# A change to a kernel

A Trainium2 kernel in Tile. Each change is traced through the code before it is run; then its result is given, and at the end why.

## The inputs

From the reference program:

~~~python
D_MODEL = 1024
BATCH = 1
SEQ = 1024
DEPTH = 1
DEC_BATCH = 1
DEC_SEQ = 64
PAST_LEN = 512
CHUNK = 64
HEAD_DIM = 64
D_MIX = D_MODEL
FOX_HEADS = 8
FOX_W = FOX_HEADS * HEAD_DIM
POOL_GROUPS = 4
POOL_W = D_MIX // 4
POOL_GC = POOL_W // POOL_GROUPS
POOL_WINDOWS = (2, 4, 8, 16)
POOL_STATE = max(POOL_WINDOWS) - 1
MEM_HEADS = 4
MEM_W = MEM_HEADS * HEAD_DIM
MEM_TOKENS = 256
QBLK = 128
EPS = 1e-6
NEG = -1e30
SCALE = HEAD_DIM ** -0.5
IN_SIZES = (FOX_W, FOX_W, FOX_W, FOX_W, FOX_HEADS, POOL_W, POOL_W, MEM_W, MEM_W)
IN_SPLITS = tuple(int(i) for i in np.cumsum(IN_SIZES)[:-1])
D_IN = int(sum(IN_SIZES))
kernel_name = "hymba_fox_pool_mem_stream_step"
_drawn_inputs = setup_inputs
def setup_inputs(seed: int = 0) -> dict:
    key = jax.random.key(seed)
    ks = jax.random.split(key, 20)
    nrm = jax.random.normal
    f32 = jnp.float32
    return {
        "x_prompt": nrm(ks[0], (BATCH, SEQ, D_MODEL), f32),
        "x_sample": nrm(ks[1], (DEC_BATCH, DEC_SEQ, D_MODEL), f32),
        "mem_prompt": nrm(ks[2], (BATCH, MEM_TOKENS, D_MODEL), f32),
        "cache_fox_k": nrm(ks[3], (DEPTH, DEC_BATCH, PAST_LEN, FOX_HEADS, HEAD_DIM), f32),
        "cache_fox_v": nrm(ks[4], (DEPTH, DEC_BATCH, PAST_LEN, FOX_HEADS, HEAD_DIM), f32),
        "cache_fox_logf": jax.nn.log_sigmoid(3.0 + nrm(ks[5], (DEPTH, DEC_BATCH, PAST_LEN, FOX_HEADS), f32)),
        "cache_mem_k": nrm(ks[6], (DEPTH, DEC_BATCH, MEM_TOKENS, MEM_HEADS, HEAD_DIM), f32),
        "cache_mem_v": nrm(ks[7], (DEPTH, DEC_BATCH, MEM_TOKENS, MEM_HEADS, HEAD_DIM), f32),
        "state_pool": nrm(ks[8], (DEPTH, DEC_BATCH, POOL_STATE, POOL_W), f32),
        "g_norm": 1.0 + 0.02 * nrm(ks[9], (DEPTH, D_MODEL), f32),
        "w_in": nrm(ks[10], (DEPTH, D_MODEL, D_IN), f32) * D_MODEL ** -0.5,
        "b_f": jax.random.uniform(ks[11], (DEPTH, FOX_HEADS), f32, 1.0, 5.0),
        "w_pool": nrm(ks[12], (DEPTH, POOL_GROUPS, POOL_GC, POOL_GC), f32) * POOL_GC ** -0.5,
        "pool_scale": 0.5 + 0.1 * nrm(ks[13], (DEPTH, POOL_W), f32),
        "g_mem": 1.0 + 0.02 * nrm(ks[14], (DEPTH, D_MODEL), f32),
        "w_mem_kv": nrm(ks[15], (DEPTH, D_MODEL, 2 * MEM_W), f32) * D_MODEL ** -0.5,
        "w_out": nrm(ks[16], (DEPTH, D_MIX, D_MODEL), f32) * D_MIX ** -0.5,
        "g_final": 1.0 + 0.02 * nrm(ks[17], (D_MODEL,), f32),
    }
def setup_inputs(seed=0):
    import zlib
    import numpy as np
    out = dict(_drawn_inputs(seed))
    spreads = {}
    factors = {'cache_fox_logf': 5.678,
     'state_pool': 5.649,
     'g_norm': 2.824,
     'g_mem': 2.884,
     'g_final': 2.862}
    for name, (base, spread) in spreads.items():
        noise = np.random.default_rng([zlib.crc32(name.encode()), seed]).standard_normal(out[name].shape)
        drawn = base * np.exp(spread * noise) if base else spread * noise
        out[name] = __import__('jax').numpy.asarray(drawn.astype(out[name].dtype))
    for name, factor in factors.items():
        out[name] = (out[name] * factor).astype(out[name].dtype)
    return out
~~~

## The kernel

This version passes the check below. Parts that the changes do not touch are left out, as marked.

~~~python
from contextlib import ExitStack
import concourse.bass as bass
import concourse.tile as tile
from concourse import mybir
from concourse._compat import with_exitstack
F32 = mybir.dt.float32
F32R = mybir.dt.float32r
BF16 = mybir.dt.bfloat16
AF = mybir.ActivationFunctionType
ALU = mybir.AluOpType
AX = mybir.AxisListType
P = 128
D = 1024
KT = 8
NPR = 1024
NSA = 64
NT = NPR + NSA
PAST = 512
HD = 64
MEM = 256
EPS = 1e-6
SCALE = HD ** -0.5
BIG = 3.0e38
MARGIN = 0.4
HB = 1
WARM = 10
CH = [(0, 256), (256, 512), (768, 320)]
LAST = (2, 1, 0)
NQ = NT + NSA
TQ, TK, TGF, TU, TGP, TQM, TGM = 0, 4, 8, 12, 14, 16, 18
class Op:
    __slots__ = (
        "eng", "fn", "args", "kw", "dur", "lat", "port", "mode", "table", "succ", "npred", "ready",
        "level", "seq", "start", "end", "bytes", "rank", "ways",
    )
class Planner:
    ENG = ("tensor", "vector", "scalar", "gpsimd", "sync")
    OUTS = ("out", "accum_out")
    def __init__(self, nc, tc):
        self.nc, self.tc = nc, tc
        self.ops = []
        self.acc = {}
        self.slots = {}
        self.alloc = {}
        self.users = {}
        self.home = {}
        self.free = {e: 0.0 for e in self.ENG}
        self.lock = {"vector": 0.0, "gpsimd": 0.0}
        self.mode = self.table = None
        self.dma = [0.0] * 16
        for e in self.ENG:
            setattr(self, e, _Eng(self, e))
    def tile(self, pool, shape, dtype, tag=None, name=None, bufs=None):
        kw = {} if bufs is None else {"bufs": bufs}
        t = pool.tile(shape, dtype, tag=tag or name, name=name, **kw)
        self.home[t.tensor.name] = pool.name
        key = (pool.name, tag or name)
        n = pool.bufs if bufs is None else bufs
        ring = self.slots.setdefault(key, [])
        ring.append(t.tensor.name)
        if len(ring) > n:
            self.alloc[t.tensor.name] = ring[-n - 1]
        return t
    @staticmethod
    def box(ap):
        t = ap.tensor
        if bass.MemoryType.PSUM in str(ap.space):
            return t.name, 0, P, 0, 1 << 30
        row = 1
        for d in list(t.shape)[1:]:
            row *= d
        lo = hi = ap.offset
        for step, n in ap.ap:
            hi += step * (n - 1)
        p0, p1 = lo // row, hi // row
        if p0 == p1:
            return t.name, p0, p0, lo % row, hi % row
        hf = lo % row + sum(s * (n - 1) for s, n in ap.ap if s < row)
        return t.name, p0, p1, lo % row, min(hf, row - 1)
    def add(self, eng, fn, args, kw):
        op = Op()
        op.eng, op.fn, op.args, op.kw = eng, fn, args, kw
        op.seq, op.succ, op.npred, op.ready, op.level = len(self.ops), [], 0, 0.0, 0.0
        op.mode = op.table = op.start = op.bytes = None
        op.port = False
        aps = [(i == 0, a) for i, a in enumerate(args)] + [(k in self.OUTS, a) for k, a in kw.items()]
        aps = [(w, a) for w, a in aps if hasattr(a, "tensor")]
        writes = [a for w, a in aps if w]
        reads = [a for w, a in aps if not w]
        self.cost(op, writes, reads)
        homes = {self.home.get(a.tensor.name) for a in writes + reads}
        into = {self.home.get(a.tensor.name) for a in writes}
        urgent = into & {"ps", "pt", "po"} if eng == "tensor" else "pp" in homes or "wp" in into
        op.rank = -1 if urgent else 0
        preds = set()
        for w, a in aps:
            name, p0, p1, f0, f1 = self.box(a)
            hist = self.acc.setdefault(name, [])
            keep = []
            for h in hist:
                hw, q0, q1, g0, g1, o = h
                hit = q0 <= p1 and p0 <= q1 and g0 <= f1 and f0 <= g1
                if hit and (w or hw) and o is not op:
                    preds.add(o)
                if not (w and hit and p0 <= q0 and q1 <= p1 and f0 <= g0 and g1 <= f1) or o is op:
                    keep.append(h)
            keep.append((w, p0, p1, f0, f1, op))
            self.acc[name] = keep
            self.users.setdefault(name, []).append(op)
        for o in preds:
            self.link(o, op)
        self.ops.append(op)
        return op
    @staticmethod
    def link(o, op):
        if o.start is not None:
            op.ready = max(op.ready, o.end + o.lat)
        elif op not in o.succ:
            o.succ.append(op)
            op.npred += 1
    def cost(self, op, writes, reads):
        size = lambda a: a.free_size()
        sb = lambda a: bass.MemoryType.PSUM not in str(a.space) and bass.MemoryType.DRAM not in str(a.space)
        n = size(writes[0]) if writes else 1
        e, fn = op.eng, op.fn
        op.lat = 0.10
        if e == "tensor":
# ... lines 128 to 132 left out
            f32 = lhs.dtype == F32
            if fn == "transpose" or op.kw.get("is_transpose"):
                op.dur = max(0.108 * cols / 128, 0.00085 * n)
            elif f32:
                op.dur = 2 * max(0.108 * cols / 128, 0.0009 * n)
            else:
                op.dur = max(0.108, 0.008 + 0.000435 * n)
            op.lat = 0.25
        elif fn == "dma_start":
            run = min(a.ap[-1][1] if a.ap[-1][0] == 1 else 1 for a in (writes[0], reads[0]))
            total = 1
            for d in writes[0].shape:
                total *= d
            slow = [next((c for _, c in a.ap if c > 1), 1) for a in (writes[0], reads[0])]
            op.ways = max(k for k in range(1, 17) if not any(c % k for c in slow))
            op.dur = 0.5
            op.bytes = total / run / op.ways * (0.009 + 4 * run / 27300)
            op.lat = 4.0 + op.bytes
        elif e == "vector":
            if fn in ("tensor_tensor_reduce", "tensor_reduce"):
                n = size(reads[0])
            one = fn in ("tensor_scalar", "tensor_copy")
            fast = one and all(sb(a) for a in writes + reads)
            op.dur = 0.2 + 0.00054 * n if fast else 0.15 + 0.00104 * n
            if "accum_out" in op.kw:
                op.dur += 0.08
            wide = [a for a in reads if a.free_size() > 1 or n == 1]
            op.port = fast and n > 8 or sum(sb(a) for a in wide) > 1
        elif e == "scalar":
# ... lines 162 to 171 left out
    def flush(self, margin):
# ... lines 173 to 183 left out
        for op in reversed(ops):
            op.level = max([s.level for s in op.succ], default=0.0) + op.dur + op.lat
        waiting = {e: [o for o in ops if o.eng == e and not o.npred] for e in self.ENG}
        lock = self.lock
        done = []
        while len(done) < len(ops):
# ... lines 190 to 220 left out
            for s in op.succ:
                same = s.eng == e and op.bytes is None
                gap = 0.0 if same else op.lat
                if s.eng == "tensor" and not same:
                    gap += margin
                s.ready = max(s.ready, op.end + gap)
                s.npred -= 1
                if s.npred == 0:
                    waiting[s.eng].append(s)
        done.sort(key=lambda o: o.start)
        with self.tc.manual_schedule():
# ... lines 232 to 234 left out
class _Eng:
    def __init__(self, plan, eng):
        self._plan, self._eng = plan, eng
    def __getattr__(self, fn):
        return lambda *a, **k: self._plan.add(self._eng, fn, a, k)
class _Pool:
    def __init__(self, plan, pool):
        self._plan, self._pool = plan, pool
    def tile(self, shape, dtype, tag=None, name=None, bufs=None):
        return self._plan.tile(self._pool, shape, dtype, tag, name, bufs)
# ... lines 245 to 251 left out
):
    nc = Planner(tc.nc, tc)
    PSUM = bass.MemoryType.PSUM
    def pool(name, bufs, space=None, to=ctx):
        kw = {} if space is None else {"space": space}
        return _Pool(nc, to.enter_context(tc.tile_pool(name=name, bufs=bufs, **kw)))
    cp = pool("cp", 1)
    dram = pool("dram", 1, bass.MemoryType.DRAM)
    pp, ps, pt, po = (pool(n, 2, PSUM) for n in ("pp", "ps", "pt", "po"))
    big = pool("big", 1)
    wp = pool("wp", 2)
    rp = pool("rp", 5)
    uid = [0]
    done = set()
    def nm(s):
        uid[0] += 1
        return f"{s}_{uid[0]}"
    def pst():
        return ps.tile([P, 512], F32, tag="s", name=nm("s"))
    def ptt():
        return pt.tile([P, 512], F32, tag="pt", name=nm("pt"))
    def ppt():
        return pp.tile([P, 512], F32, tag="pp", name=nm("pp"))
    def row(name):
        return rp.tile([P, 512], F32, tag="row", name=nm(name))
    def otile():
        return po.tile([P, 512], F32, tag="o", name=nm("o"))
    def mm(out, lhsT, rhs, start, stop):
        nc.tensor.matmul(out, lhsT=lhsT, rhs=rhs, start=start, stop=stop)
    def half(par):
        return slice(64 * par, 64 * par + 64), slice(64 - 64 * par, 128 - 64 * par)
    qd = [dram.tile([4 * HD, 2, NQ], F32, name=f"qd{j}") for j in range(6)]
    kd = [dram.tile([4 * HD, NT + PAST], F32, name=f"kd{j}") for j in range(4)]
    md = [dram.tile([4 * HD, 2 * MEM], F32, name=f"md{j}") for j in range(2)]
    gated = [
        [dram.tile([r, n], F32, name=f"gated{r}_{t0}") for t0, n in CH] for r in (768, 256)
    ]
    catd = [dram.tile([D, 256 if c < 4 else NSA], F32, name=f"catd{c}") for c in range(5)]
    rsd = dram.tile([5, 24, P], F32, name="rsd")
    gpd = dram.tile([160, P], F32, name="gpd")
    gsd = dram.tile([40, P], F32, name="gsd")
    st = ExitStack()
    sp = pool("sp", 1, to=st)
    def cload(name, src, shp, eng=None, pool=cp):
        t = pool.tile(shp, F32, name=name)
        if eng is not None:
            eng.dma_start(t, src)
        return t
    gn_s = cload("gn_s", gn, [P, KT], nc.scalar, pool=sp)
    gm_s = cload("gm_s", None, [P, KT], pool=sp)
    ident = cload("ident", ident_d, [P, P])
    bf_s = cload("bf_s", None, [P, 8], pool=sp)
# ... lines 304 to 308 left out
    ones1 = cp.tile([P, 1], F32, name="ones1")
    nc.vector.memset(ones1, 1.0)
    onesm = sp.tile([P, P], F32, name="onesm")
    nc.vector.memset(onesm, 1.0)
    zt = sp.tile([P, 9, 8], F32, name="zt")
    nc.vector.memset(zt, 0.0)
    zall = sp.tile([P, 25, 8], F32, name="zall")
    nc.gpsimd.memset(zall, 0.0)
    lfs = zall[:, 20:25, :]
    rcol = cp.tile([P, 12], F32, name="rcol")
    wm = sp.tile([P, 512], BF16, name="wm")
    nc.vector.memset(wm, 0.0)
    warm = otile()
    for _ in range(WARM):
        mm(warm, wm[:, :P], wm, True, True)
    sq0 = sp.tile([P, 1], F32, name="sq0")
    nc.scalar.activation(sq0, ones1, AF.Sqrt)
    def xset(s):
        return [
            big.tile([P, KT, n], F32R, tag=f"x{s}{c}", name=f"x{s}{c}")
            for c, (_, n) in enumerate(CH)
        ]
    xhi = xset("h")
    xlo = xset("l")
    def quarter_ms(out, ss):
        nc.vector.tensor_scalar(out, ss, 0.25 / D, 0.25 * EPS, op0=ALU.mult, op1=ALU.add)
    def rsqrt(out, ms, pool):
        m, n = ms.shape
        t = pool.tile([P, 4], F32, tag="rsb", name=nm("rt"))[:m, :n]
        nc.scalar.activation(t, ms, AF.Sqrt)
        nc.vector.reciprocal(out, t)
        if n == 1:
            nc.vector.scalar_tensor_tensor(out, out, ms, t, op0=ALU.mult, op1=ALU.add)
        else:
            nc.vector.tensor_tensor(out, out, ms, op=ALU.mult)
            nc.vector.tensor_tensor(out, out, t, op=ALU.add)
        nc.vector.reciprocal(out, out)
    WC = 1056
    def split_w(raw, n, a, eng=None, pool=None):
        hi = (pool or wp).tile([P, WC], F32R, tag="whi", name=nm("whi"))
        lo = (pool or wp).tile([P, WC], F32R, tag="wlo", name=nm("wlo"))
        nc.scalar.copy(hi[:, :n], raw[:, :n])
        step = n if eng else 512
        for c in range(0, n, step):
            e = slice(c, c + step)
            (eng or nc.gpsimd).tensor_tensor(lo[:, e], raw[:, e], hi[:, e], op=ALU.subtract)
        v = lambda t: t[:, :n].rearrange("p (a b) -> p a b", a=a)
        return v(hi), v(lo)
    def nat(pool):
        return pool.tile([P, D], F32, tag="nat", name=nm("nat"), bufs=3)
    def load_w(src, a, b, eng=None, pool=None, rpool=None):
        raw = nat(rpool) if rpool else wp.tile([P, D], F32, tag="wr", name=nm("wr"), bufs=1)
        nc.sync.dma_start(raw[:, : a * b].rearrange("p (a b) -> p a b", a=a), src)
        return split_w(raw, a * b, a, eng, pool)
    def load_v(g, a, wpool_, rpool, steps=(4,), hi_eng=None, lo_eng=None):
        gw = 264 if g == 0 else 256
        raw = rpool.tile([P, WC], F32, tag="wr", name=nm("wr"), bufs=3)[:, : 4 * gw]
        hi = wpool_.tile([P, WC], F32R, tag="whi", name=nm("whi"))[:, : 4 * gw]
        lo = wpool_.tile([P, WC], F32R, tag="wlo", name=nm("wlo"))[:, : 4 * gw]
# ... lines 368 to 380 left out
    def mm3(acc, trip, n):
        for i, (l, r) in enumerate(trip):
            mm(acc, l, r, i == 0, i == n - 1)
    def split_g(raw, g_s, n, hi, lo, ks=range(KT)):
        for k in ks:
            nc.scalar.activation(hi(k), raw[:, k, :n], AF.Copy, scale=g_s[:, k : k + 1])
            nc.vector.scalar_tensor_tensor(
                lo(k), raw[:, k, :n], g_s[:, k : k + 1], hi(k), op0=ALU.mult, op1=ALU.subtract
            )
    def rstd(pool, src, n, col):
        nt = (n + P - 1) // P
        ss = pool.tile([P, 4], F32, tag="ss4", name=nm("ss4"))
# ... lines 393 to 405 left out
        ms = pool.tile([P, 4], F32, tag="rsa", name=nm("ms"))[:, :nt]
# ... lines 407 to 409 left out
    def vacc():
        vt_n[0] += 1
        return (ppt, pst, ppt, pst, otile, ptt, pst)[vt_n[0] % 7]()
# ... lines 413 to 453 left out
    rb = cp.tile([P, NT], F32, name="rb")
    def bcast(dst, cols):
        acc = pst()
        n = 0
        for col, m in cols:
            nc.tensor.transpose(
                acc[:, n : n + m], rcol[:m, col : col + 1].to_broadcast([m, P]), ident[:m, :m]
            )
            n += m
        nc.vector.tensor_copy(dst, acc[:, :n])
    def f_chain1(fp):
        z = zt.rearrange("p a b -> p (a b)")
        t = {}
        for nme in ("az", "e", "l", "mn", "r"):
            t[nme] = fp.tile([P, 72], F32, tag="fc" + nme, name=nm("fc"), bufs=1)
# ... lines 469 to 486 left out
        tall = fp.tile([P, 25, 8], F32, tag="tall", name="tall", bufs=1)
# ... lines 488 to 497 left out
    def f_chain2(tall):
        gps = pst()
        f = lambda t: t.rearrange("p a b -> p (a b)")
        mm(gps[:, :200], onesm, f(tall), True, False)
        mm(gps[:, :200], tri, f(zall), False, True)
        return gps
# ... lines 504 to 510 left out
        gt = ptt()
# ... lines 512 to 521 left out
    def proj_chunk(w, evac, ci):
        wh, wl = w
        t0, n = CH[ci]
        acc = ppt()
        trip = []
        for k in range(KT):
            xh, xl = xhi[ci][:, k, :], xlo[ci][:, k, :]
            trip += [(wh[:, k, :], xh), (wh[:, k, :], xl), (wl[:, k, :], xh)]
        mm3(acc[:, :n], trip, 24)
        evac(acc, ci, t0, n)
    wq = {}
    def get_w(tidx):
        if tidx not in wq:
            wq[tidx] = load_w(wt[tidx], KT, P)
        return wq[tidx]
    def proj(tidx, evac):
        w = get_w(tidx)
        for ci in range(3):
            proj_chunk(w, evac, ci)
            next(side[0], None)
    side = [iter(())]
    def proj2(t1, e1, t2, e2):
        we = [(get_w(t), e) for t, e in ((t1, e1), (t2, e2))]
        for ci in LAST:
            for w, e in we:
                proj_chunk(w, e, ci)
    def halves():
        return rp.tile([P, 2, NQ], F32R, tag="hl", name=nm("hl"), bufs=HB)
    def split(hl, src, c0, n):
        hi, lo = hl[:, 0, c0 : c0 + n], hl[:, 1, c0 : c0 + n]
        nc.scalar.copy(hi, src)
        nc.gpsimd.tensor_tensor(lo, src, hi, op=ALU.subtract)
    def q_tile(j):
        hl = halves()
        def f(acc, ci, t0, n):
            t = row("qr")
            nc.vector.scalar_tensor_tensor(
                t[:, :n], acc[:, :n], SCALE, rb[:, t0 : t0 + n], op0=ALU.mult, op1=ALU.mult
            )
            if ci == 2:
                nc.vector.tensor_copy(t[:, n : n + NSA], t[:, n - NSA : n])
            for a, b, c in ((0, 512, 0), (512, NPR, P), (NPR, NQ, -512)):
                a, b = max(a, t0), min(b, t0 + n + (NSA if ci == 2 else 0))
                if a < b:
                    split(hl, t[:, a - t0 : b - t0], a + c, b - a)
            if ci == 2:
                for r in range(4):
                    nc.sync.dma_start(qd[j][r * HD : r * HD + HD], hl[r // 2 :: 2].bitcast(F32))
        return f
    def store_k(dst, hl, c0, n):
        for r in range(4):
            nc.sync.dma_start(
                dst[r * HD : r * HD + HD, c0 : c0 + n], hl[r // 2 :: 2, r % 2, :n].bitcast(F32)
            )
    def small_halves():
        return sp.tile([P, 2, 512], F32R, tag="hm", name=nm("hm"), bufs=2)
    def cache_k(dst, src, j, c0, n):
        raw = sp.tile([P, 512], F32, tag="ck", name=nm("ck"))
        nc.sync.dma_start(raw[:, :n], src[j * P : j * P + P, :])
        hl = small_halves()
        split(hl, raw[:, :n], 0, n)
        store_k(dst[j], hl, c0, n)
    def k_tile(j):
        hl = halves()
        def f(acc, ci, t0, n):
            t = row("kr")
            nc.vector.tensor_tensor(t[:, :n], acc[:, :n], rb[:, t0 : t0 + n], op=ALU.mult)
            nc.sync.dma_start(kT_o[j * P : j * P + P, t0 : t0 + n], t[:, :n])
            split(hl, t[:, :n], t0, n)
            if ci == 2:
                store_k(kd[j][:, :], hl[:, :, :NPR], 0, NPR)
                store_k(kd[j][:, :], hl[:, :, NPR:], NPR + PAST, NSA)
        return f
    def gate_tile(r0):
        def f(acc, ci, t0, n):
            t = row("gr")
            nc.vector.tensor_tensor(t[:, :n], acc[:, :n], rb[:, t0 : t0 + n], op=ALU.mult)
            th = row("gt")
            nc.scalar.activation(th[:, :n], t[:, :n], AF.Tanh, scale=0.5)
            nc.vector.scalar_tensor_tensor(
                t[:, :n], th[:, :n], 1.0, t[:, :n], op0=ALU.add, op1=ALU.mult
            )
            g, r = divmod(r0, 768)
            nc.sync.dma_start(gated[g][ci][r : r + P, :n], t[:, :n])
        return f
    with st:
        xp = pool("xp", 2, to=st)
        xTr = xT.rearrange("(k p) t -> p k t", p=P)
        ws = {0: [], 1: []}
        sx = xp.tile([P, KT, P], F32R, tag="sx", name="sx", bufs=1)
        def load_x(ci):
            t0, n = CH[ci]
            raw = xp.tile([P, KT, 512], F32, tag="xr", name=f"xr{ci}", bufs=2)
            steps = (2, 2, 2, 2) if ci == 2 else (4, 4)
            for i, step in enumerate(steps):
                a = sum(steps[:i])
                nc.sync.dma_start(raw[:, a : a + step, :n], xTr[:, a : a + step, t0 : t0 + n])
                if ci == 2:
                    if a % 4 == 0:
                        gen = load_v(0, a // 4, wp, xp, (2, 2), None, (nc.vector, nc.gpsimd)[a // 4])
                        ws[0].append(next(gen))
                    else:
                        next(gen)
# ... lines 625 to 631 left out
        def load_r(ci):
            t0, n = CH[ci]
            rstd(xp, xn[t0 : t0 + n], n, t0 // P)
        def proj_v(ci):
            t0, n = CH[ci]
            ts = range(t0 // P, (t0 + n + P - 1) // P)
            for g in (0, 1):
                if ci == 2 and g == 0:
                    v_tiles(g, ts, ws[g])
                else:
                    for t in ts:
                        v_tiles(g, [t], ws[g])
            bcast(rb[:, t0 : t0 + n], [(t, P if t < 8 else NSA) for t in ts])
        def load_c():
            nc.sync.dma_start(ident, ident_d)
            nc.sync.dma_start(bf_s, bf.unsqueeze(0).to_broadcast([P, 8]))
        def load_w1():
            for a in (0, 1):
                ws[1].append(next(load_v(1, a, xp, xp, (4,), (None, nc.vector)[a])))
        load_x(2)
        load_c()
# ... lines 653 to 657 left out
        for ci in (0, 1):
# ... lines 659 to 666 left out
        for j in range(4):
            cache_k(kd, ckT, j, NPR, PAST)
        for j in range(2):
            cache_k(md, cmkT, j, MEM, MEM)
        rbm = xp.tile([P, MEM], F32, tag="rbm", name="rbm", bufs=1)
        mhl = xp.tile([P, KT, 512], F32R, tag="xr", name="mhl", bufs=2)
# ... lines 673 to 721 left out
    ap_ = pool("ap", 2)
    def small(shape, tag):
        return ap_.tile(shape, F32, tag=tag, name=nm(tag), bufs=6)
    def split_v(dst, src, par):
        a, b = half(par)
        nc.scalar.copy(dst[:, :, a], src)
        nc.gpsimd.tensor_tensor(dst[:, :, b], src, dst[:, :, a], op=ALU.subtract)
    def load_q(j, par):
        out = []
        for tag, c0, n in (("qa", 0, 512 + P), ("qb", 512 + P, 512)):
            q = ap_.tile([P, 2, n], F32R, tag=tag, name=nm(tag), bufs=1)
            nc.sync.dma_start(q.bitcast(F32), qd[j][par * P : par * P + P, :, c0 : c0 + n])
            out.append(q)
        return out
    def q_part(q, c):
        t = q[c in (2, 3)]
        c0, n = ((0, 256), (256, 256), (0, 256), (256, 256), (512, P))[c]
        return t[:, 0, c0 : c0 + n], t[:, 1, c0 : c0 + n]
    def score(out, q, qs, kst, ks0, n):
        mm(out, q[0][:, qs], kst[:, ks0 : ks0 + n], True, False)
        mm(out, q[1][:, qs], kst[:, ks0 : ks0 + n], False, True)
    def nbt(n):
        tag, w = ("nb", 512) if n <= 512 else ("nc", NPR)
        return ap_.tile([P, w], F32, tag=tag, name=nm(tag))
    def ptile(n=1024):
        tag, w, bufs = ("P", 512, 4) if n <= 512 else ("Q", 1024, 3)
        return ap_.tile([P, w], F32, tag=tag, name=nm(tag), bufs=bufs)
    def softmax_tail(Pt, m, rows, n, rs, src=None):
        nc.scalar.activation(
            Pt[:rows, :n], Pt[:rows, :n] if src is None else src, AF.Exp, bias=m,
            scale=-1.0 if src is None else 1.0, accum_out=rs[:rows],
        )
    rsum = ap_.tile([P, 5, 24], F32, name="rsum_all", bufs=1)
    def rs_col(c, head, i=0):
        return rsum[:, c, 12 * i + head : 12 * i + head + 1]
    def store_rinv(c):
        m, n = (P, 24) if c < 4 else (NSA, 12)
        ri = small([P, 24], "rinv")
        nc.vector.reciprocal(ri[:m, :n], rsum[:m, c, :n])
        tp = ptt()
        nc.tensor.transpose(tp[:n, :m], ri[:m, :n], ident[:m, :m])
        rt = row("rt")
        nc.vector.tensor_copy(rt[:n, :m], tp[:n, :m])
        nc.sync.dma_start(rsd[c, :n, :m], rt[:n, :m])
    def pt_split(src, a, b):
        hi = ap_.tile([P, 512], F32R, tag="phi", name=nm("phi"))
        lo = ap_.tile([P, 512], F32R, tag="plo", name=nm("plo"))
        nc.scalar.copy(hi[:, a:b], src[:, a:b])
        nc.vector.tensor_tensor(lo[:, a:b], src[:, a:b], hi[:, a:b], op=ALU.subtract)
        return hi, lo
    def finish(acc, par, row0, t0, n):
        r, o = half(par)
        rows = slice(row0 + 64 * par, row0 + 64 * par + 64)
        t = ap_.tile([P, 256], F32, tag="ot", name=nm("ot"))
        nc.scalar.copy(t[r, :n], acc[o, :n])
        cat = ap_.tile([P, 256], F32, tag="cat", name=nm("cat"), bufs=3)
        nc.vector.tensor_tensor(cat[r, :n], acc[r, :n], t[r, :n], op=ALU.add)
        nc.sync.dma_start(catd[t0 // 256][rows, :n], cat[r, :n])
    def fox_load(h):
        par = h % 2
        rows = slice(64 * h, 64 * h + 64)
        ks = ap_.tile([P, NT + PAST], F32R, tag="ks", name=nm("ks"))
        nc.sync.dma_start(ks.bitcast(F32), kd[h // 2][par * P : par * P + P, :])
        vs = ap_.tile([P, 8, P], F32R, tag="vs", name=nm("vs"))
        raw = ap_.tile([P, 13, HD], F32, tag="vraw", name=nm("vraw"), bufs=1)
# ... lines 787 to 792 left out
    def fox_unit(h, c, ks, vs, q):
# ... lines 794 to 797 left out
        r0 = 8 * c * (c + 1) + h * (2 * c + 2)
# ... lines 799 to 802 left out
        bm = ap_.tile([P, P], F32, tag="bm", name=nm("bm"))
# ... lines 804 to 879 left out
    def sample_pv(Pt, nt, raw, v0, par, row0):
        pc = ap_.tile([P, 320], F32, tag="pc", name=nm("pc"), bufs=1)
# ... lines 882 to 899 left out
        g = ap_.tile([P, NSA], F32, tag="og", name=nm("og"))
        nc.scalar.copy(g[HD:], acc[HD:, :NSA])
        nc.sync.dma_start(catd[4][rows, :], g[HD:])
    def mem_load(h):
        par = h % 2
        rows = slice(64 * h, 64 * h + 64)
        km = ap_.tile([P, NT + PAST], F32R, tag="ks", name=nm("km"))
        nc.sync.dma_start(km[:, : 2 * MEM].bitcast(F32), md[h // 2][par * P : par * P + P, :])
        vm = ap_.tile([P, 8, P], F32R, tag="vs", name=nm("vm"))
        raw = ap_.tile([P, 13, HD], F32, tag="vraw", name=nm("vraw"), bufs=1)
        nc.sync.dma_start(raw[:, 0:2, :], mv_o[:, rows].rearrange("(t p) c -> p t c", p=P))
        nc.sync.dma_start(raw[:, 2:4, :], cmv[:, rows].rearrange("(t p) c -> p t c", p=P))
        split_v(vm[:, 0:2], raw[:, 0:2], par)
        return km, vm, raw, load_q(4 + h // 2, par)
# ... lines 914 to 936 left out
        hl = pt_split(tp, 0, 512)
# ... lines 938 to 958 left out
    UW = 15 + NPR + 15 + NSA
    US = 15 + NPR + 15
    UT = {}
    def u_tile(t):
        u = ap_.tile([P, UW], F32, tag="u", name=nm("u"), bufs=1)
        UT[t] = u
        nc.gpsimd.memset(u[:, 0:15], 0.0)
        nc.sync.dma_start(u[:, 15 + NPR : US], spT[t * P : t * P + P, :])
        def f(acc, ci, t0, n):
            n1 = min(n, NPR - t0)
            nc.vector.tensor_tensor(
                u[:, 15 + t0 : 15 + t0 + n1], acc[:, :n1], rb[:, t0 : t0 + n1], op=ALU.mult
            )
            if ci == 2:
                nc.vector.tensor_tensor(u[:, US:UW], acc[:, n1:n], rb[:, NPR:], op=ALU.mult)
                nc.sync.dma_start(uT_o[t * P : t * P + P, 0:15], u[:, NPR : 15 + NPR])
                nc.sync.dma_start(uT_o[t * P : t * P + P, 15:30], u[:, UW - 15 : UW])
        return f
    PM = [(i, 256, i) for i in range(0, NPR, 256)] + [(15 + NPR, NSA, NPR)]
    def pool_mix(t):
        u = UT[t]
        wr = ap_.tile([P, P], F32, tag="wpr", name=nm("wpr"), bufs=1)
        wh = ap_.tile([P, P], F32R, tag="wph", name=nm("wph"), bufs=1)
        wl = ap_.tile([P, P], F32R, tag="wpl", name=nm("wpl"), bufs=1)
        nc.sync.dma_start(wr, wpool[t])
        nc.scalar.copy(wh, wr)
        nc.vector.tensor_tensor(wl, wr, wh, op=ALU.subtract)
        al, up = slice(0, P), slice(64, P)
        for a, n, c0 in PM:
            s1, s2 = (ap_.tile([P, 272], F32, tag=g, name=nm(g), bufs=1) for g in ("s1", "s2"))
            hi = ap_.tile([P, 256], F32R, tag="po", name=nm("ph"))
            lo = ap_.tile([P, 256], F32R, tag="pl", name=nm("pl"), bufs=1)[:, :n]
            w = n + 15
            def step(dst, sr, sh, rows, valid, base=0):
                nc.gpsimd.tensor_tensor(
                    dst[rows, valid + sh : w], sr[rows, base + valid + sh : base + w],
                    sr[rows, base + valid : base + w - sh], op=ALU.add,
                )
                return valid + sh
            v1 = step(s1, u, 1, al, 0, a)
            if t == 0:
                step(s2, s1, 2, up, v1)
            else:
                v2 = step(s2, s1, 2, al, v1)
                v3 = step(s1, s2, 4, al, v2)
                step(s2, s1, 8, up, v3)
            x0 = a + 15
            for r, s in ((slice(0, 64), s1), (up, s2)):
                if c0 == 0:
                    f = small([P, 16], "fix")
                    nc.vector.tensor_tensor(f[r], s[r, 15:31], icnt[r, t, :], op=ALU.mult)
                nc.vector.scalar_tensor_tensor(
                    s1[r, 15:w], s[r, 15:w], winv[r, t : t + 1], u[r, x0 : x0 + n],
                    op0=ALU.mult, op1=ALU.subtract,
                )
                if c0 == 0:
                    nc.vector.tensor_tensor(s1[r, 15:31], f[r], u[r, x0 : x0 + 16], op=ALU.subtract)
            nc.scalar.copy(hi[:, :n], s1[:, 15:w])
            nc.vector.tensor_tensor(lo, s1[:, 15:w], hi[:, :n], op=ALU.subtract)
            acc = ppt()
            mm(acc[:, :n], wh, hi[:, :n], True, False)
            mm(acc[:, :n], wh, lo, False, False)
            mm(acc[:, :n], wl, hi[:, :n], False, True)
            g = ap_.tile([P, 256], F32, tag="po", name=nm("po"))
            nc.scalar.activation(g[:, :n], acc[:, :n], AF.Copy, scale=psc_s[:, t : t + 1])
            rows = slice(512 + t * P, 512 + t * P + P)
            b = c0
            while b < c0 + n:
                e = min(b // 256 * 256 + 256, c0 + n)
                nc.sync.dma_start(
                    catd[b // 256][rows, b % 256 : b % 256 + e - b], g[:, b - c0 : e - c0]
                )
                b = e
            yield
    def out_prep(t):
        m = P if t < 8 else NSA
        ci = 0 if t < 2 else 1 if t < 6 else 2
        o, oc = t * P - CH[ci][0], t % 2 * P
        kv = lambda x: x[:, :D].rearrange("p (k t) -> p k t", k=KT)
        hk = lambda x, w: x[:, : w * m].rearrange("p (k t) -> p k t", k=w)
        ch = kv(wp.tile([P, WC], F32R, tag="whi", name=nm("chi")))
        if t < 8:
            cl = kv(wp.tile([P, WC], F32R, tag="wlo", name=nm("clo")))
        else:
            cl = ch[:, :, m:]
        w = 512 // m
        rt = ptile()[:, : 6 * m].rearrange("p (k t) -> p k t", k=6)
        for par in (0, 1):
            nc.sync.dma_start(
                rt[64 * par : 64 * par + 64],
                rsd[min(t // 2, 4)].rearrange("(i k a) t -> i a k t", i=2, a=2)[
                    t % 2, par, :, :m
                ].unsqueeze(0).to_broadcast([64, 6, m]),
            )
        for a in range(0, KT, w):
            ct, gt = hk(ptile(512), w), hk(ptile(512), w)
            nc.sync.dma_start(
                ct, catd[t // 2][a * P : (a + w) * P, oc : oc + m].rearrange("(k p) t -> p k t", p=P)
            )
            for g, e0, e1 in ((0, 0, 6), (1, 6, 8)):
                b0, b1 = max(a, e0), min(a + w, e1)
                if b0 < b1:
                    nc.sync.dma_start(
                        gt[:, b0 - a : b1 - a, :],
                        gated[g][ci][(b0 - e0) * P : (b1 - e0) * P, o : o + m].rearrange(
                            "(k p) t -> p k t", p=P
                        ),
                    )
            ks = slice(a, a + w)
            for b0, b1, o0 in ((0, 4, 0), (6, 8, 2)):
                b0, b1 = max(a, b0), min(a + w, b1)
                if b0 < b1:
                    c_ = ct[:, b0 - a : b1 - a, :]
                    nc.vector.tensor_tensor(c_, c_, rt[:, b0 - o0 : b1 - o0, :], op=ALU.mult)
            nc.gpsimd.tensor_tensor(ct, ct, gt, op=ALU.mult)
            nc.scalar.activation(ch[:, ks, :m], ct, AF.Copy, scale=0.5)
            nc.vector.scalar_tensor_tensor(
                cl[:, ks, :m], ct, 0.5, ch[:, ks, :m], op0=ALU.mult, op1=ALU.subtract
            )
        return ch, cl
    order = (8, 0, 1, 2, 3, 4, 5, 6, 7)
    prep = {}
    gfb = []
    wi = [0]
    whi, wlo = [None] * 3, [None] * 3
    def load_wout():
        gfb.append(ap_.tile([P, UW], F32, tag="u", name="gfb", bufs=1)[:, :D])
        nc.sync.dma_start(gfb[0], gfin.unsqueeze(0).to_broadcast([P, D]))
        for ci in LAST:
            c, w = ((2, 256), (0, 512), (1, 256))[ci]
            kk = 1024 // w
            n = CH[ci][1]
            c0 = (0, 512, 768)[c]
            a = big.tile([P, KT, n], F32R, tag=f"xh{ci}", name=f"wh{c}")
            b = big.tile([P, KT, n], F32R, tag=f"xl{ci}", name=f"wl{c}")
            for i, k0 in enumerate(range(0, KT, kk)):
                raw = ptile() if i % 2 else wp.tile([P, D], F32, tag="wr", name=nm("wr"), bufs=1)
                raw = raw.rearrange("p (k c) -> p k c", k=kk)
                nc.sync.dma_start(
                    raw,
                    wout[k0 * P : (k0 + kk) * P, c0 : c0 + w].rearrange("(k p) c -> p k c", p=P),
                )
                ks = slice(k0, k0 + kk)
                nc.scalar.copy(a[:, ks, :w], raw)
                eng, parts = (nc.gpsimd, 2) if (wi[0] + i) % 3 else (nc.vector, 1)
                for p in range(parts):
                    z = slice(p * kk // parts, (p + 1) * kk // parts)
                    d = slice(k0 + z.start, k0 + z.stop)
                    eng.tensor_tensor(b[:, d, :w], raw[:, z], a[:, d, :w], op=ALU.subtract)
            whi[c], wlo[c] = a, b
            wi[0] += KT // kk
    def out_tile(t):
        m = P if t < 8 else NSA
        c = slice(t * P, t * P + m)
        if t not in prep:
            prep[t] = out_prep(t)
        xt_ = ap_.tile([P, NT + PAST], F32, tag="ks", name=nm("xt"))[:, :D]
        nc.sync.dma_start(xt_[:m], xn[c, :])
        xt = [xt_[:, :512], xt_[:, 512:]]
        ch, cl = prep[t]
        end = t == order[-1]
        ss = small([P, 4], "ss")
        xg = ptile() if end else None
        if end:
            steps = [(0, 0, 0, 512, True), (1, 1, 0, 256, True), (2, 2, 0, 256, True)]
        else:
            steps = [(1, 2, 256, 256, False), (0, 0, 0, 512, True), (1, 1, 0, 256, True)]
        accs = {}
        prev = None
        for pi, pc, o, w, full in steps:
            if pi not in accs:
                accs[pi] = ppt() if pi < 2 else pst()
            acc = accs[pi]
            trip = []
            for k in range(KT):
                trip += [(ch[:, k, :], whi[pc][:, k, :w]), (ch[:, k, :], wlo[pc][:, k, :w])]
                if t < 8:
                    trip.append((cl[:, k, :], whi[pc][:, k, :w]))
            mm3(acc[:, o : o + w], trip, len(trip))
            if not full:
                continue
            n = w if end else 512
            c0 = (0, 512, 768)[pi]
            x_ = xt[min(pi, 1)][:m, (0, 0, 256)[pi] : (0, 0, 256)[pi] + n]
            if t == 8:
                tt_ = row("ysl")
                nc.scalar.copy(tt_[:m], acc[m:, :])
                nc.vector.tensor_tensor(x_, tt_[:m], x_, op=ALU.add)
            nc.vector.tensor_tensor(x_, acc[:m, :n], x_, op=ALU.add)
            sp_ = ss[:m, pi : pi + 1]
            sq = nbt(512)
            nc.scalar.activation(sq[:m, :n], x_, AF.Square, accum_out=sp_)
            if prev is None:
                quarter_ms(sp_, sp_)
            else:
                nc.vector.scalar_tensor_tensor(
                    sp_, sp_, 0.25 / D, prev, op0=ALU.mult, op1=ALU.add
                )
            prev = sp_
            if end:
                nc.vector.tensor_tensor(xg[:, c0 : c0 + n], x_, gfb[0][:m, c0 : c0 + n], op=ALU.mult)
        r = small([P, 1], "fr")
        rsqrt(r[:m], ss[:m, pi : pi + 1], ap_)
        for nh in (0, 1):
            cols = slice(nh * 512, nh * 512 + 512)
            if not end:
                nc.vector.scalar_tensor_tensor(
                    xt[nh][:m], xt[nh][:m], r[:m], gfb[0][:m, cols], op0=ALU.mult, op1=ALU.mult
                )
                nc.sync.dma_start(y_o[c, cols], xt[nh][:m])
            elif nh:
                nc.vector.tensor_scalar(xg[:, cols], xg[:, cols], r, None, op0=ALU.mult)
                nc.sync.dma_start(y_o[c, cols], xg[:, cols])
            else:
                nc.scalar.activation(xg[:, cols], xg[:, cols], AF.Copy, scale=r)
                nc.scalar.dma_start(y_o[c, cols], xg[:, cols])
    def project(name):
        kind, j = name[:-1], int(name[-1])
        if name in done:
            return
        done.add(name)
        if kind == "q":
            proj(TQ + j, q_tile(j))
        elif kind == "k":
            proj(TK + j, k_tile(j))
        elif kind == "gf":
            proj(TGF + j, gate_tile(j * P))
        elif kind == "qm":
            proj(TQM + j, q_tile(4 + j))
        elif kind == "u":
            proj(TU + j, u_tile(j))
        elif kind == "gp":
            proj(TGP + j, gate_tile(512 + j * P))
        else:
            proj2(TGM, gate_tile(768), TGM + 1, gate_tile(768 + P))
    def group(hs):
        st = []
        for kind, h in hs:
            if kind == "f":
                project(f"q{h // 2}")
                project(f"k{h // 2}")
                st.append((kind, h) + fox_load(h))
            else:
                project(f"qm{h // 2}")
                st.append((kind, h) + mem_load(h))
        last = hs[-1] == ("f", 7)
        for kind, h, a, b, r, q in st:
            (fox_sample if kind == "f" else mem_sample)(h, a, r, q)
        if last:
            store_rinv(4)
        for c in range(4):
            for kind, h, a, b, r, q in st:
                (fox_unit if kind == "f" else mem_unit)(h, c, a, b, q)
            if last:
                store_rinv(c)
# ... lines 1214 to 1217 left out
    for name in plan.split("|"):
        head, fill = name.split(":")
        group([(head[0], int(head[1]))])
        for x in fill.split():
            project(x)
            if x[0] == "u":
                side[0] = pool_mix(int(x[1]))
    for _ in side[0]:
        pass
    load_wout()
    for t in order:
        out_tile(t)
    nc.flush(MARGIN)
def _layout(inp):
    import numpy as np
    f = {k: np.asarray(v) for k, v in inp.items()}
    c = np.ascontiguousarray
    x = np.concatenate([f["x_prompt"][0], f["x_sample"][0]], axis=0)
    w = f["w_in"][0]
    mix = np.arange(P).reshape(2, HD).T.ravel()
    def pairs(m):
        return m.reshape(-1, 2, HD, m.shape[1]).transpose(0, 2, 1, 3).reshape(m.shape)
    def col_tile(m, a):
        return m[:, a : a + P].reshape(KT, P, P).transpose(1, 0, 2)
    def wide(m, a, n):
        return m[:, a : a + n].reshape(KT, P, n).transpose(1, 0, 2)
    o_q, o_k, o_v, o_gf, o_z, o_u, o_gp, o_qm, o_gm = 0, 512, 1024, 1536, 2048, 2056, 2312, 2568, 2824
    starts = (
# ... lines 1246 to 1248 left out
    )
    wp = np.zeros((2, P, P), np.float32)
    for g in range(4):
        a = 64 * (g % 2)
        wp[g // 2, a : a + 64, a : a + 64] = f["w_pool"][0, g]
    wmkv = f["w_mem_kv"][0]
    win = np.array([2, 4, 8, 16])
# ... lines 1256 to 1259 left out
    return {
# ... lines 1261 to 1267 left out
        "spT": c(f["state_pool"][0, 0].T),
        "gn": c(f["g_norm"][0].reshape(KT, P).T),
        "wt": c(np.stack(
            [col_tile(w, a)[:, :, mix if a < o_v or o_qm <= a < o_gm else slice(None)] for a in starts]
        )),
        "wv0": c(np.concatenate([wide(w, o_v, 256), wide(w, o_z, 8)], axis=2)),
        "wv1": c(wide(w, o_v + 256, 256)),
        "bf": c(f["b_f"][0]),
        "wpool": wp,
        "psc": c(f["pool_scale"][0].reshape(2, P).T),
        "gm": c(f["g_mem"][0].reshape(KT, P).T),
        "wmk": c(np.stack([col_tile(wmkv, a)[:, :, mix] for a in (0, P)])),
        "wmv": c(wide(wmkv, 256, 256)),
# ... lines 1281 to 1288 left out
_OUTS = [(NT, D), (512, NT), (NT, 512), (NT, 8), (256, MEM), (MEM, 256), (256, 30)]
def kernel(**inputs):
# ... lines 1291 to 1296 left out
    for name, a in lay.items():
        arrays[f"in_{name}_dram"] = a
        args.append(
            nc.dram_tensor(
# ... lines 1301 to 1303 left out
    for i, shape in enumerate(_OUTS):
        args.append(nc.dram_tensor(f"out_{i}_dram", shape, F32, kind="ExternalOutput").ap())
# ... lines 1306 to 1326 left out
~~~

## The check

Each version is built for the chip and then run in the instruction-level simulator with its race detector on. The run must end, and the outputs must be finite and agree with the reference within bounds. A version can fail by a data race, a semaphore race, a deadlock, NaN or inf, wrong values, a read of memory that it has not written, or a refusal by the build. The simulator fills memory that was never written with NaN and refuses most reads of bytes that still belong to an earlier tile. Tile gives a tile its slot at its first write; tiles of one tag take their slots in the order in which the code first writes them, while other ready work may be reordered; a deadlock over slots is found when the kernel is built.

## Change 1, to the kernel above

~~~diff
--- before.py
+++ after.py
@@ -47,6 +47,7 @@
         self.free = {e: 0.0 for e in self.ENG}
         self.lock = {"vector": 0.0, "gpsimd": 0.0}
         self.mode = self.table = None
+        self.calm = False
         self.dma = [0.0] * 16
         for e in self.ENG:
             setattr(self, e, _Eng(self, e))
@@ -91,7 +92,7 @@
         homes = {self.home.get(a.tensor.name) for a in writes + reads}
         into = {self.home.get(a.tensor.name) for a in writes}
         urgent = into & {"ps", "pt", "po"} if eng == "tensor" else "pp" in homes or "wp" in into
-        op.rank = -1 if urgent else 0
+        op.rank = -1 if urgent and not self.calm else 0
         preds = set()
         for w, a in aps:
             name, p0, p1, f0, f1 = self.box(a)
@@ -283,9 +284,7 @@
     qd = [dram.tile([4 * HD, 2, NQ], F32, name=f"qd{j}") for j in range(6)]
     kd = [dram.tile([4 * HD, NT + PAST], F32, name=f"kd{j}") for j in range(4)]
     md = [dram.tile([4 * HD, 2 * MEM], F32, name=f"md{j}") for j in range(2)]
-    gated = [
-        [dram.tile([r, n], F32, name=f"gated{r}_{t0}") for t0, n in CH] for r in (768, 256)
-    ]
+    gated = [dram.tile([768, n], F32, name=f"gated_{t0}") for t0, n in CH]
     catd = [dram.tile([D, 256 if c < 4 else NSA], F32, name=f"catd{c}") for c in range(5)]
     rsd = dram.tile([5, 24, P], F32, name="rsd")
     gpd = dram.tile([160, P], F32, name="gpd")
@@ -592,17 +591,18 @@
                 store_k(kd[j][:, :], hl[:, :, :NPR], 0, NPR)
                 store_k(kd[j][:, :], hl[:, :, NPR:], NPR + PAST, NSA)
         return f
-    def gate_tile(r0):
+    def gate_tile(r0, kept=None):
         def f(acc, ci, t0, n):
             t = row("gr")
             nc.vector.tensor_tensor(t[:, :n], acc[:, :n], rb[:, t0 : t0 + n], op=ALU.mult)
             th = row("gt")
             nc.scalar.activation(th[:, :n], t[:, :n], AF.Tanh, scale=0.5)
+            out = t[:, :n] if kept is None else kept[:, t0 : t0 + n]
             nc.vector.scalar_tensor_tensor(
-                t[:, :n], th[:, :n], 1.0, t[:, :n], op0=ALU.add, op1=ALU.mult
-            )
-            g, r = divmod(r0, 768)
-            nc.sync.dma_start(gated[g][ci][r : r + P, :n], t[:, :n])
+                out, th[:, :n], 1.0, t[:, :n], op0=ALU.add, op1=ALU.mult
+            )
+            if kept is None:
+                nc.sync.dma_start(gated[ci][r0 : r0 + P, :n], out)
         return f
     with st:
         xp = pool("xp", 2, to=st)
@@ -1036,9 +1036,16 @@
         o, oc = t * P - CH[ci][0], t % 2 * P
         kv = lambda x: x[:, :D].rearrange("p (k t) -> p k t", k=KT)
         hk = lambda x, w: x[:, : w * m].rearrange("p (k t) -> p k t", k=w)
-        ch = kv(wp.tile([P, WC], F32R, tag="whi", name=nm("chi")))
+        spare = order.index(t) % 3 == 2
+        if spare:
+            ch = ap_.tile([P, KT, P], F32R, tag="vs", name=nm("chi"))
+        else:
+            ch = kv(wp.tile([P, WC], F32R, tag="whi", name=nm("chi")))
         if t < 8:
-            cl = kv(wp.tile([P, WC], F32R, tag="wlo", name=nm("clo")))
+            if spare:
+                cl = ap_.tile([P, KT, P], F32R, tag="vs", name=nm("clo"))
+            else:
+                cl = kv(wp.tile([P, WC], F32R, tag="wlo", name=nm("clo")))
         else:
             cl = ch[:, :, m:]
         w = 512 // m
@@ -1055,22 +1062,22 @@
             nc.sync.dma_start(
                 ct, catd[t // 2][a * P : (a + w) * P, oc : oc + m].rearrange("(k p) t -> p k t", p=P)
             )
-            for g, e0, e1 in ((0, 0, 6), (1, 6, 8)):
-                b0, b1 = max(a, e0), min(a + w, e1)
-                if b0 < b1:
-                    nc.sync.dma_start(
-                        gt[:, b0 - a : b1 - a, :],
-                        gated[g][ci][(b0 - e0) * P : (b1 - e0) * P, o : o + m].rearrange(
-                            "(k p) t -> p k t", p=P
-                        ),
-                    )
+            b1 = min(a + w, 6)
+            nc.sync.dma_start(
+                gt[:, : b1 - a, :],
+                gated[ci][a * P : b1 * P, o : o + m].rearrange("(k p) t -> p k t", p=P),
+            )
             ks = slice(a, a + w)
             for b0, b1, o0 in ((0, 4, 0), (6, 8, 2)):
                 b0, b1 = max(a, b0), min(a + w, b1)
                 if b0 < b1:
                     c_ = ct[:, b0 - a : b1 - a, :]
                     nc.vector.tensor_tensor(c_, c_, rt[:, b0 - o0 : b1 - o0, :], op=ALU.mult)
-            nc.gpsimd.tensor_tensor(ct, ct, gt, op=ALU.mult)
+            c_ = ct[:, : b1 - a, :]
+            nc.gpsimd.tensor_tensor(c_, c_, gt[:, : b1 - a, :], op=ALU.mult)
+            if a + w > 6:
+                c_ = ct[:, 6 - a :, :]
+                nc.gpsimd.tensor_tensor(c_, c_, kept[0][:, :, t * P : t * P + m], op=ALU.mult)
             nc.scalar.activation(ch[:, ks, :m], ct, AF.Copy, scale=0.5)
             nc.vector.scalar_tensor_tensor(
                 cl[:, ks, :m], ct, 0.5, ch[:, ks, :m], op0=ALU.mult, op1=ALU.subtract
@@ -1127,7 +1134,8 @@
         prev = None
         for pi, pc, o, w, full in steps:
             if pi not in accs:
-                accs[pi] = ppt() if pi < 2 else pst()
+                ring = (ppt, pst, ptt, otile)[order.index(t) % 4]
+                accs[pi] = ring() if pi < 2 else (pst if ring is ppt else ppt)()
             acc = accs[pi]
             trip = []
             for k in range(KT):
@@ -1172,6 +1180,7 @@
             else:
                 nc.scalar.activation(xg[:, cols], xg[:, cols], AF.Copy, scale=r)
                 nc.scalar.dma_start(y_o[c, cols], xg[:, cols])
+    kept = []
     def project(name):
         kind, j = name[:-1], int(name[-1])
         if name in done:
@@ -1190,7 +1199,9 @@
         elif kind == "gp":
             proj(TGP + j, gate_tile(512 + j * P))
         else:
-            proj2(TGM, gate_tile(768), TGM + 1, gate_tile(768 + P))
+            gm_t = rp.tile([P, 2, NQ], F32, tag="hl", name="gmg", bufs=HB)
+            kept.append(gm_t)
+            proj2(TGM, gate_tile(0, gm_t[:, 0]), TGM + 1, gate_tile(0, gm_t[:, 1]))
     def group(hs):
         st = []
         for kind, h in hs:
@@ -1224,6 +1235,7 @@
                 side[0] = pool_mix(int(x[1]))
     for _ in side[0]:
         pass
+    nc.calm = True
     load_wout()
     for t in order:
         out_tile(t)
~~~

### Trace

1. The hunks in order.
- `self.calm = False`: a new Planner attribute.
- `op.rank`: the urgent rank -1 is given only while not calm.
- `gated`: two DRAM lists (768 and 256 rows) become one list of three [768, n] tiles.
- `gate_tile(r0, kept=None)`: the result goes to `kept[:, t0:t0+n]` in SBUF, or to `t` plus a DMA to `gated[ci]`.
- `out_prep`: every third tile in `order` takes `ch`/`cl` from `ap_` tag `vs` (2 slots) instead of `whi`/`wlo`.
- `out_prep` gating: one DMA for rows below 768; the gpsimd product is split between `gt` and `kept[0]`.
- `out_tile`: the accumulator ring rotates over pp, ps, pt, po.
- `project`: a `gmg` tile [P, 2, NQ] F32 with tag `hl`, `bufs=HB`, that is 1.
- `nc.calm = True` before `load_wout()`.

2. Names and closures. `kept = []` is set in the enclosing function before any `project` call, and `out_prep` runs only from `out_tile`, later still. The parameter `kept` of `gate_tile` shadows the list only inside that function. `order` is bound before `out_tile` runs. `nc` is the Planner, which has no `__slots__`, so `nc.calm` reaches `add`. All names resolve.

3. Rows of `gated`. Writers: `gate_tile(j * P)` for gf uses r0 = 0, 128, 256, 384; `gate_tile(512 + j * P)` uses 512 and 640, so the last row is 767. That fits 768. The gm calls pass r0 = 0, but there `kept is None` is false, so no DMA overwrites row 0. Closed by `if kept is None:`.

4. Columns of `gmg`. `proj2` runs ci = 2, 1, 0, each for both tiles. Writes cover 768:1088, 256:768 and 0:256 of both `gm_t[:, 0]` and `gm_t[:, 1]`. NQ is 1088 + 64 = 1152, so columns 1088:1152 stay unwritten. Reads are `t * P : t * P + m`: t = 8 reads 1024:1088, t = 0 reads 0:128, t = 7 reads 896:1024. No unwritten byte is read.

5. The split product. For t = 8, m = 64, w = 8, a = 0: b1 = 6, `gt[:, :6]` is loaded from `gated[2][0:768, 256:320]`, `ct[:, :6]` is multiplied by it, and `ct[:, 6:]` ([P, 2, 64]) by `kept[0]` ([P, 2, 64]). For t = 0, m = 128, w = 4: a = 0 gives b1 = 4, full `gt`, and 4 > 6 is false. With a = 4, b1 = 6, rows 512:768 go to `gt[:, :2]`, then `ct[:, 2:]` takes `kept`. For t = 7 the same, with ci = 2, o = 128, columns 128:256 of 320. Is any unloaded part of `gt` read? Both read and load use `: b1 - a`. Block k = 6 holds catd rows 768:896, which formerly met gated row group 768 from TGM; `gm_t[:, 0]` is TGM too, partition p for partition p. Values agree.

6. Engine legality. The added gpsimd op has only SBUF operands, as the Trainium skill's PSUM page requires (GpSimd has no PSUM port). VectorE writes `kept` from two SBUF rows starting at partition 0, as before. F32 and F32R tiles already share a tag: `po` in `pool_mix` holds both.

7. Life of `gmg`. Tag `hl` has one slot, and `gmg` is read until the last `out_prep`. Would a later `halves()` wait on that for ever? A later q, k or qm tile would need the slot before the reads that free it could run. The plan string is left out, so the order of names is not printed. What is printed: `proj2` visits `LAST = (2, 1, 0)`, and `load_wout` refills `xh{ci}`/`xl{ci}` in the same `LAST` order. That handover suits gm being the last reader of `xhi`; every `halves()` user goes through `proj` and reads `xhi` too. The printed lines point to gm being last; the suspicion stays as residual risk. In the other direction, `gmg` waits on the previous `hl` tile's splits and DMA stores, all issued earlier.

8. Row tiles. `gr` and `gt` are still read by the `scalar_tensor_tensor`; removing the DMA removes a reader of `t`, so its slot frees earlier. The removed DRAM round trip took with it a write-to-read dependency; its replacement is vector write to gpsimd read on `gmg`, which `add` records through `self.box` and Tile synchronises.

9. Tag `vs`. `order.index(t) % 3 == 2` holds at indices 2, 5, 8, so t = 1, 4, 7. Each takes `chi` then `clo`, filling both slots. `alloc` makes `chi` of t = 4 wait on `chi` of t = 1 and `clo` on `clo`. t = 1's matmuls are traced in `out_tile(1)`, before `out_prep(4)`, so these edges run forward. Earlier `vs` users are the head loads, all traced before. Shape [P, 8, P] equals the old one, so no space grows. For t = 8, index 0, `spare` is false, so `cl = ch[:, :, m:]` still uses the `whi` tile.

10. Is all of the spare `ch` written before the matmul reads `ch[:, k, :]`? m = 128, ks = 0:4 then 4:8: all 1024 elements, `cl` likewise. The `whi` and `wlo` rings keep two slots and lose users, with order kept.

11. PSUM rings. Indices 0..8 give pp, ps, pt, po, pp, ps, pt, po, pp. A normal tile asks twice (pi = 1, then 0), exactly two slots. At the end, t = 7, index 8: `ring` is `ppt`, used for pi = 0 and 1; pi = 2 takes `pst`. No third slot of a ring is needed within one tile. All are [P, 512] F32, one bank each; 4 pools × 2 = 8 banks.

12. Do two groups in one bank spoil each other? In acc 1, columns 256:512 finish their 24 matmuls (16 for t = 8) before columns 0:256 start. The first_mm of the second group clears bits, not data, by the Trainium skill's PSUM page, and the first group is complete. The choice of bank does not alter this. VectorE and ScalarE reads are ordered by Tile's bank tracking.

13. `calm`. It only lowers a rank in the choice among ready ops. Dependencies come from `preds` and `alloc`; the selection lines in `flush` are left out. `tc.manual_schedule()` follows a planned order, and every edge found in steps 7, 9 and 11 runs forward in trace order.

14. Forecast. No certain fault was found. The riskiest access is the read of `kept[0][:, :, t * P : t * P + m]` from the single-slot `hl` tag; its contents are covered by both `proj2` evacuations, and the matching `for ci in LAST` orders support gm being the last projection. If the hidden plan placed a q, k or qm projection after gm, a slot deadlock would come first. A pass is expected.

Verdict before the run: it passes the check (chance of passing: 82 in 100).

### Result

The version read memory that it had not written, or went out of bounds.

~~~text
RuntimeError: Attempt to read data for sbuf tensor P_1430_2859 (id: 1062) accessed memory that's potentially conflicting with
  - P_1309_2730 (line 56, id: 966)
~~~

## Trying a fix

The message refuses a read through P_1430_2859 of bytes still belonging to P_1309_2730, an earlier tile of tag `P`. In `out_prep`, `ct` and `gt` come from that tag by `ptile(512)`. The change sets `b1 = min(a + w, 6)` and loads only `gt[:, : b1 - a, :]`. The later loop `for b0, b1, o0 in ((0, 4, 0), (6, 8, 2))` rebinds `b1`, leaving `min(a + w, 8)`. For t = 8 (a = 0, w = 8) `gt` receives six blocks and the gpsimd product reads eight; for other t, a = 4 loads two and reads four. Step 5 missed the rebinding. The new product line reusing `b1` set it off. The load bound must survive the loop: a separate name serves both load and product, and blocks 6 and 7 then meet only `kept`.

~~~diff
--- before.py
+++ after.py
@@ -1063,8 +1063,8 @@
                 ct, catd[t // 2][a * P : (a + w) * P, oc : oc + m].rearrange("(k p) t -> p k t", p=P)
             )
-            b1 = min(a + w, 6)
+            g1 = min(a + w, 6)
             nc.sync.dma_start(
-                gt[:, : b1 - a, :],
-                gated[ci][a * P : b1 * P, o : o + m].rearrange("(k p) t -> p k t", p=P),
+                gt[:, : g1 - a, :],
+                gated[ci][a * P : g1 * P, o : o + m].rearrange("(k p) t -> p k t", p=P),
             )
             ks = slice(a, a + w)
@@ -1074,6 +1074,6 @@
                     c_ = ct[:, b0 - a : b1 - a, :]
                     nc.vector.tensor_tensor(c_, c_, rt[:, b0 - o0 : b1 - o0, :], op=ALU.mult)
-            c_ = ct[:, : b1 - a, :]
-            nc.gpsimd.tensor_tensor(c_, c_, gt[:, : b1 - a, :], op=ALU.mult)
+            c_ = ct[:, : g1 - a, :]
+            nc.gpsimd.tensor_tensor(c_, c_, gt[:, : g1 - a, :], op=ALU.mult)
             if a + w > 6:
                 c_ = ct[:, 6 - a :, :]
~~~

With `g1` untouched by the inner loop, the product reads exactly the blocks loaded: six for t = 8, four and then two for the rest. Blocks 6 and 7 are multiplied once, by `kept[0]`. No tile, slot or space total changes. The build had already accepted the slots before the read was refused, which speaks against a deadlock over `hl`. The remaining risk is a value or race fault later in the output stage that the stop hid. A pass is likely. Chance of passing: 91 in 100.

The patched version passed the check.

The pass confirms that the read past the load in `gt` was the fault, and the check found no second one behind it; the version was not run on a chip. The patch cures it: the product covers just the loaded blocks, with no order added and nothing of the change given up. Blocks 6 and 7 do not meet "only `kept`", nor are they "multiplied once": the loop's `(6, 8, 2)` trip also multiplies them by `rt`.

## Why change 1 failed

The deciding rule is that most reads of bytes which the tile has not rewritten since the slot's earlier tile are refused; it comes from the check. Before the change, one or two loads per pass filled all of `gt`, and the product took `ct` and `gt` whole, so the loop's `b1` was not used after it. By the code a chip would be harmed (not run): `ct` blocks 6 and 7 would be multiplied by stale data, then by `kept[0]`.

The trace in hindsight. Step 5 failed. It asked "Is any unloaded part of `gt` read?" and closed with "Both read and load use `: b1 - a`", assuming that equal text meant an equal value. The loop between them, with `b0, b1 = max(a, b0), min(a + w, b1)`, was printed as context in the diff. Running it by hand for the step's own cases `t = 8` and `a = 4` would have shown the bound change. It would also have shown that, for t = 8, "`ct[:, :6]` is multiplied by it" was false: the product took all eight blocks. "Values agree" holds for the pairing of blocks 6 and 7 with `kept`, but not for their products, which also took in stale `gt`.

Step 2 checked that names resolve and examined the shadowed `kept`, but did not look for a rebinding inside `out_prep`. The slot deadlock feared in step 7 was only a residual risk: such a deadlock is found when the kernel is built, and the failing version was built and reached a read in the simulator. The patched version, which leaves `gmg` and tag `hl` alone, passed.

To carry over. When a change computes a slice bound before a Python loop and uses it again after, check whether the loop's targets or its body rebind that name, and evaluate the bound at each use for every tile shape.
